# A change to a kernel

A Trainium2 kernel in Tile. Each change is traced through the code before it is run; then its result is given, and at the end why.

## The inputs

From the reference program:

~~~python
D_MODEL = 2048
BATCH = 1
SEQ = 256
DEPTH = 1
MEM_LEN = 256
MIX_W = D_MODEL
LRU_W = MIX_W // 4
LRU_BLOCKS = 4
LRU_CONV = 4
LRU_C = 8.0
ML_W = 3 * MIX_W // 8
ML_HEADS = 4
ML_DH = ML_W // ML_HEADS
ML_QKV_BLOCK = 4
ML_CONV = 4
ML_CHUNK = 128
MO_W = MIX_W - LRU_W - ML_W
MO_HEADS = 6
MO_DH = MO_W // MO_HEADS
MOBA_BLOCK = 256
MOBA_TOPK = 3
MOBA_Q_CHUNK = 16
XA_HEADS = 4
XA_DH = 128
XA_W = XA_HEADS * XA_DH
RMS_EPS = 1e-6
LN_EPS = 1e-5
NEG_INF = -1e30
SPLIT_SIZES = (LRU_W, LRU_W, ML_W, ML_W, ML_W, ML_HEADS, ML_HEADS, MO_W, MO_W, MO_W, MO_W)
IN_COLS = sum(SPLIT_SIZES)
SPLIT_POINTS = tuple(int(v) for v in np.cumsum(SPLIT_SIZES)[:-1])
kernel_name = "hybrid_lru_mlstm_moba_block"
~~~

The reference program's inputs, by name, type and shape:

~~~text
x: float32 [1, 256, 2048]
mem: float32 [1, 256, 2048]
mix_norm_g: float32 [1, 2048]
w_in: float32 [1, 2048, 6408]
lru_conv_w: float32 [1, 4, 512]
lru_conv_b: float32 [1, 512]
lru_wa: float32 [1, 4, 128, 128]
lru_ba: float32 [1, 512]
lru_wx: float32 [1, 4, 128, 128]
lru_bx: float32 [1, 512]
lru_lambda: float32 [1, 512]
ml_conv_w: float32 [1, 4, 768]
ml_conv_b: float32 [1, 768]
ml_wq: float32 [1, 192, 4, 4]
ml_wk: float32 [1, 192, 4, 4]
ml_wv: float32 [1, 192, 4, 4]
ml_bi: float32 [1, 4]
ml_bf: float32 [1, 4]
ml_norm_g: float32 [1, 768]
w_out: float32 [1, 2048, 2048]
xa_norm_g: float32 [1, 2048]
mem_norm_g: float32 [1, 2048]
xa_wq: float32 [1, 2048, 512]
xa_wkv: float32 [1, 2048, 1024]
xa_wo: float32 [1, 512, 2048]
final_norm_g: float32 [2048]
~~~

## The kernel

This version passes the check below.

~~~python
from collections import deque
from contextlib import ExitStack
import concourse.bass as bass
import concourse.tile as tile
from concourse import mybir
from concourse._compat import with_exitstack
from concourse.masks import make_identity
F32 = mybir.dt.float32
F32R = mybir.dt.float32r
AF = mybir.ActivationFunctionType
OP = mybir.AluOpType
AX = mybir.AxisListType
PSUM = bass.MemoryType.PSUM
T = 256
D = 2048
NK = D // 128
ML_DH = 192
RMS_EPS = 1e-6
LN_EPS = 1e-5
SLOPES = [0.25, 0.0625, 0.015625, 0.00390625, 0.5, 0.125]
DH_SCALE = 128 ** -0.5
ML_SCALE = ML_DH ** -0.5
O_LX, O_LZ, O_U, O_O, O_Z, O_IF, O_Q, O_K, O_V, O_MZ = (
    0, 512, 1024, 1792, 2560, 3328, 3336, 4104, 4872, 5640)
def _cols(*starts):
    return [(s, 128) for s in starts]
def _t(off, *tiles):
    return [off + 128 * i for i in tiles]
GROUPS = [
    ("lx", "w_in", "W", "x", _cols(*_t(O_LX, 0, 1, 2, 3))),
    ("u0", "w_in", "W", "x", _cols(*_t(O_U, 0, 1, 2, 3))),
    ("u1", "w_in", "W", "x", _cols(*_t(O_U, 4, 5), *_t(O_LZ, 0, 1))),
    ("o0", "w_in", "X", "x", [(O_O, 384), (O_IF, 8)]),
    ("o1", "w_in", "X", "x", [(O_O + 384, 384)]),
    ("q0", "w_in", "W", "x", _cols(*_t(O_LZ, 2, 3), *_t(O_Q, 0, 1))),
    ("q1", "w_in", "W", "x", _cols(*_t(O_Q, 2, 3, 4, 5))),
    ("k0", "w_in", "W", "x", _cols(*_t(O_K, 0, 1, 2, 3))),
    ("k1", "w_in", "W", "x", _cols(*_t(O_K, 4, 5), *_t(O_Z, 0, 1))),
    ("z0", "w_in", "W", "x", _cols(*_t(O_Z, 2, 3, 4, 5))),
    ("v0", "w_in", "X", "x", [(O_V, 384)]),
    ("v1", "w_in", "X", "x", [(O_V + 384, 384)]),
    ("z1", "w_in", "W", "x", _cols(*_t(O_MZ, 0, 1, 2, 3))),
    ("z2", "w_in", "W", "x", _cols(*_t(O_MZ, 4, 5))),
    ("out0", "w_out", "X", "y", [(0, 512)]),
    ("out1", "w_out", "X", "y", [(512, 512)]),
    ("out2", "w_out", "X", "y", [(1024, 512)]),
    ("out3", "w_out", "X", "y", [(1536, 512)]),
    ("ck", "xa_wkv", "W", "m", _cols(0, 128, 256, 384)),
    ("cq", "xa_wq", "W", "h", _cols(0, 128, 256, 384)),
    ("cv", "xa_wkv", "X", "m", [(512, 512)]),
    ("wo0", "xa_wo", "X", "c", [(0, 512)]),
    ("wo1", "xa_wo", "X", "c", [(512, 512)]),
    ("wo2", "xa_wo", "X", "c", [(1024, 512)]),
    ("wo3", "xa_wo", "X", "c", [(1536, 512)]),
]
VEC = [("mix_g", 16), ("xa_g", 16), ("mem_g", 16), ("cw", 16), ("cb", 4), ("ba", 4), ("bx", 4),
       ("lam", 4), ("mcw", 24), ("mcb", 6), ("ng", 6), ("wq", 24), ("wk", 96), ("wv", 24), ("bif", 8)]
VO = {}
_n = 0
for _name, _w in VEC:
    VO[_name] = _n
    _n += _w
NV = _n
def _chunks():
    out, off = [], 0
    for g, (name, mat, kind, act, cols) in enumerate(GROUPS):
        n = sum(c for _, c in cols)
        nk = 4 if mat == "xa_wo" else NK
        kc = 4 if n <= 256 else 2
        for j in range(nk // kc):
            out.append((g, j, kc, n, off))
            off += kc * 128 * n
    return out, off
CHUNKS, WS_SIZE = _chunks()
@with_exitstack
def kernel_body(ctx: ExitStack, tc: tile.TileContext, xT, memT, x, mem, ws, vec_d, lw_d, fg_d, out):
    nc = tc.nc
    V, S, P, G = nc.vector, nc.scalar, nc.tensor, nc.gpsimd
    cst = ctx.enter_context(tc.tile_pool(name="cst", bufs=1))
    acts = ctx.enter_context(tc.tile_pool(name="acts", bufs=8))
    wraw = ctx.enter_context(tc.tile_pool(name="wraw", bufs=4))
    whl = ctx.enter_context(tc.tile_pool(name="whl", bufs=6))
    wk = ctx.enter_context(tc.tile_pool(name="wk", bufs=1))
    bdp = ctx.enter_context(tc.tile_pool(name="bdp", bufs=2))
    sm = ctx.enter_context(tc.tile_pool(name="sm", bufs=1))
    accp = ctx.enter_context(tc.tile_pool(name="accp", bufs=4, space=PSUM))
    psp = ctx.enter_context(tc.tile_pool(name="psp", bufs=4, space=PSUM))
    ctx.enter_context(tc.manual_schedule())
    RAW_BUFS, SPLIT_AHEAD, WARM = 4, 4, 4
    nps = [0]
    def ps():
        nps[0] += 1
        return psp.tile([128, 512], F32, tag="ps", name=f"ps{nps[0]}")
    def big(tag, *shape):
        n = 1
        for s in shape:
            n *= s
        t = wk.tile([128, 1556], F32, tag=f"w{tag}", name=f"w{tag}")
        v = t[:, :n]
        if len(shape) == 2:
            v = v.rearrange("p (a b) -> p a b", a=shape[0])
        elif len(shape) == 3:
            v = v.rearrange("p (a b c) -> p a b c", a=shape[0], b=shape[1])
        return v
    def small(name, *shape):
        t = sm.tile([128, *shape], F32, name=name, tag=name)
        return t
    def tt(out, a, b, op):
        V.tensor_tensor(out, a, b, op)
    def stt(out, a, s, b, op0, op1):
        V.scalar_tensor_tensor(out, a, s, b, op0=op0, op1=op1)
    raw, hi_w, lo_w = {}, {}, {}
    vec = cst.tile([128, NV], F32, name="vec")
    def vc(name, i, n=1):
        return vec[:, VO[name] + i:VO[name] + i + n]
    def load(i, part=(0, 1)):
        if i >= len(CHUNKS):
            return
        g, j, kc, n, off = CHUNKS[i]
        if i not in raw:
            raw[i] = wraw.tile([128, 1024], F32, tag="raw", name=f"raw{i}")
        r = raw[i]
        if i < 2:
            for kk in part:
                nc.sync.dma_start(r[:, kk * n:kk * n + n], bass.AP(tensor=ws.tensor, offset=ws.offset + off + kk * n,
                                                                  ap=[[2 * n, 128], [1, n]]))
            return
        nc.sync.dma_start(r[:, :kc * n], bass.AP(tensor=ws.tensor, offset=ws.offset + off,
                                                 ap=[[kc * n, 128], [1, kc * n]]))
    def split(i, part=(0, 1)):
        if i >= len(CHUNKS):
            return
        g, j, kc, n, off = CHUNKS[i]
        r = raw[i]
        if i in hi_w:
            h, l = hi_w[i], lo_w[i]
        else:
            h = whl.tile([128, 1024], F32R, tag="wh", name=f"wh{i}")
            l = whl.tile([128, 1024], F32R, tag="wl", name=f"wl{i}")
        if i < 2:
            for kk in part:
                sl = slice(kk * n, (kk + 1) * n)
                S.activation(h[:, sl], r[:, sl], AF.Copy)
                tt(l[:, sl], r[:, sl], h[:, sl].bitcast(F32), OP.subtract)
        elif GROUPS[g][0] == "cq":
            for kk in range(2):
                sl = slice(kk * n, (kk + 1) * n)
                gk = vc("xa_g", 2 * j + kk)
                S.activation(h[:, sl], r[:, sl], AF.Copy, scale=gk)
                stt(l[:, sl], r[:, sl], gk, h[:, sl].bitcast(F32), OP.mult, OP.subtract)
        else:
            S.activation(h[:, :kc * n], r[:, :kc * n], AF.Copy)
            tt(l[:, :kc * n], r[:, :kc * n], h[:, :kc * n].bitcast(F32), OP.subtract)
        hi_w[i], lo_w[i] = h, l
    act_hi = {"x": [None] * 8, "y": [None] * 8, "m": [None] * 8, "h": [None] * 8, "c": [None] * 2}
    act_lo = {"x": [None] * 8, "y": [None] * 8, "m": [None] * 8, "h": [None] * 8, "c": [None] * 2}
    def act_pair(which, j):
        tag = "y" if which in "ym" else "x"
        h = acts.tile([128, 512], F32R, tag="h" + tag, name=f"ah_{which}{j}")
        l = acts.tile([128, 512], F32R, tag="l" + tag, name=f"al_{which}{j}")
        act_hi[which][j], act_lo[which][j] = h, l
        return h, l
    staged = {}
    def stage_load(which, src, j, part=(0, 2)):
        k0, k1 = part
        if j % 3 == 0 and k0 == 0:
            staged["big"] = big({"x": (5, 6, 7), "m": (5, 6, 9)}[which][j // 3], 3, 2, 256)
        t = staged["big"][:, j % 3]
        staged[which, j] = t
        nc.sync.dma_start(t[:, k0:k1], src[:, 2 * j + k0:2 * j + k1, :])
    def stage_split(which, gname, j, part=(0, 2)):
        t = staged[which, j]
        h, l = act_pair(which, j) if part[0] == 0 else (act_hi[which][j], act_lo[which][j])
        for kk in range(*part):
            sl = slice(kk * 256, kk * 256 + 256)
            gk = vc(gname, 2 * j + kk)
            if which == "x" and j < 2:
                V.tensor_scalar(h[:, sl], t[:, kk, :], gk, None, op0=OP.mult)
            else:
                S.activation(h[:, sl], t[:, kk, :], AF.Copy, scale=gk)
            stt(l[:, sl], t[:, kk, :], gk, h[:, sl].bitcast(F32), OP.mult, OP.subtract)
    def split_pair(which, j, src):
        h, l = act_pair(which, j)
        S.activation(h, src, AF.Copy)
        tt(l, src, h.bitcast(F32), OP.subtract)
    acc = {}
    def mm(i):
        g, j, kc, n, off = CHUNKS[i]
        name, mat, kind, act, cols = GROUPS[g]
        h, l = hi_w.pop(i), lo_w.pop(i)
        if j == 0:
            acc[g] = [accp.tile([128, 512], F32, tag="acc", name=f"acc_{name}{b}") for b in range(2)]
        a = acc[g]
        for kk in range(kc):
            k = kc * j + kk
            xh, xl = act_hi[act][k // 2], act_lo[act][k // 2]
            first, last, b = k == 0, k == NK - 1, k % 2 * 256
            if kind == "W":
                mv_h, mv_l = xh[:, b:b + 256], xl[:, b:b + 256]
                for m in range(n // 128):
                    o = a[m // 2][:, (m % 2) * 256:(m % 2) * 256 + 256]
                    sl = slice(kk * n + m * 128, kk * n + m * 128 + 128)
                    P.matmul(o, h[:, sl], mv_h, start=first and m % 2 == 0, stop=False, skip_group_check=True)
                    P.matmul(o, h[:, sl], mv_l, start=False, stop=False, skip_group_check=True)
                    if i:
                        P.matmul(o, l[:, sl], mv_h, start=False, stop=last, skip_group_check=True)
                for m in range(n // 128 if i == 0 else 0):
                    o = a[m // 2][:, (m % 2) * 256:(m % 2) * 256 + 256]
                    sl = slice(kk * n + m * 128, kk * n + m * 128 + 128)
                    P.matmul(o, l[:, sl], mv_h, start=False, stop=False, skip_group_check=True)
            else:
                mh, ml = h[:, kk * n:kk * n + n], l[:, kk * n:kk * n + n]
                for t in range(2):
                    if name == "cv" and j == 7:
                        continue
                    o = a[t][:, :n]
                    sl = slice(b + t * 128, b + t * 128 + 128)
                    P.matmul(o, xh[:, sl], mh, start=first, stop=False)
                    P.matmul(o, xh[:, sl], ml, start=False, stop=False)
                    P.matmul(o, xl[:, sl], mh, start=False, stop=last)
        if name == "cv" and j == 7:
            for t in range(2):
                for kk in range(2):
                    sl = slice(kk * 256 + t * 128, kk * 256 + t * 128 + 128)
                    P.matmul(a[t], xh[:, sl], h[:, kk * n:kk * n + n], start=False, stop=False)
                    P.matmul(a[t], xh[:, sl], l[:, kk * n:kk * n + n], start=False, stop=False)
                    P.matmul(a[t], xl[:, sl], h[:, kk * n:kk * n + n], start=False, stop=kk == 1)
    warm = small("warm", 2)
    V.memset(warm, 0.0)
    S.activation(warm, warm, AF.Copy)
    load(0, (0,))
    stage_load("x", xT, 0, (0, 1))
    nc.scalar.dma_start(vec, vec_d)
    stage_load("x", xT, 0, (1, 2))
    load(0, (1,))
    for j in range(1, 3):
        stage_load("x", xT, j)
        load(j)
    ones = cst.tile([128, 256], F32, name="ones")
    V.memset(ones, 1.0)
    p = ps()
    for _ in range(WARM):
        P.matmul(p[:, :256], ones[:, :128], ones, start=True, stop=True)
    ident = cst.tile([128, 128], F32, name="ident")
    make_identity(nc, ident)
    lw = big(9, 8, 128)
    def iota_dist(tile_ap, base):
        n = tile_ap.shape[-1]
        G.iota(tile_ap, pattern=[[-1, n]], base=base, channel_multiplier=1, allow_small_or_imprecise_dtypes=True)
        G.affine_select(tile_ap, tile_ap, pattern=[[-1, n]], compare_op=OP.is_ge, fill=1e32, base=base,
                        channel_multiplier=1)
    dmask = cst.tile([128, 32, 4], F32, name="dmask")
    bd = {}
    def expand(name, blk):
        t = bdp.tile([128, 6, 128], F32, name=f"bd_{name}", tag="bd")
        bd[name] = t
        for c in range(6):
            G.tensor_tensor(t[:, c, :].rearrange("p (b o) -> p b o", o=4), dmask,
                            blk(c)[:, None, :].to_broadcast([128, 32, 4]), OP.mult)
    def late_consts():
        G.memset(dmask, 1.0)
        G.affine_select(dmask, dmask, pattern=[[-4, 32], [0, 4]], compare_op=OP.is_ge, fill=0.0, base=0,
                        channel_multiplier=1)
        G.affine_select(dmask, dmask, pattern=[[4, 32], [0, 4]], compare_op=OP.is_ge, fill=0.0, base=3,
                        channel_multiplier=-1)
        qk, tmp = small("wqk", 6, 4), small("wqk_t", 6, 4)
        wq = vc("wq", 0, 24).rearrange("p (c o) -> p c o", o=4)
        wk_ = vc("wk", 0, 96).rearrange("p (c d o) -> p c d o", d=4, o=4)
        for o in range(4):
            dst = tmp if o else qk
            G.tensor_tensor(dst, wk_[:, :, :, o], wq[:, :, o:o + 1].to_broadcast([128, 6, 4]), OP.mult)
            if o:
                G.tensor_tensor(qk, qk, tmp, OP.add)
        expand("qk", lambda c: qk[:, c, :])
        expand("v", lambda c: vc("wv", 4 * c, 4))
    half = small("half", 8)
    V.memset(half, -0.5)
    def rstd_of(out_t, ssq, n, eps):
        V.tensor_scalar(out_t, ssq, 1.0 / n, eps, op0=OP.mult, op1=OP.add)
        w = out_t.shape[-1]
        G.tensor_tensor(out_t, out_t, half[:, :w], OP.pow)
    def log1p(out_t, e, name):
        n = e.shape[-1]
        s, q, s2 = small(name + "_s", n), small(name + "_q", n), small(name + "_s2", n)
        V.tensor_scalar(q, e, 2.0, None, op0=OP.add)
        V.reciprocal(q, q)
        tt(s, e, q, OP.mult)
        tt(s2, s, s, OP.mult)
        V.tensor_scalar(q, s2, 1.0 / 15.0, None, op0=OP.mult)
        for c in (13, 11, 9, 7, 5, 3):
            stt(q, q, 1.0 / c, s2, OP.add, OP.mult)
        stt(q, q, 1.0, s, OP.add, OP.mult)
        V.tensor_scalar(out_t, q, 2.0, None, op0=OP.mult)
    sp8, nsp8 = small("sp8", 4), small("nsp8", 4)
    def softplus_lam():
        lam = vc("lam", 0, 4)
        e, m = small("sp_e", 4), small("sp_m", 4)
        stt(e, lam, -1.0, lam, OP.mult, OP.max)
        S.activation(e, e, AF.Exp, scale=-1.0)
        log1p(sp8, e, "sp")
        V.tensor_scalar(m, lam, -1.0, 0.0, op0=OP.mult, op1=OP.max)
        tt(sp8, sp8, m, OP.add)
        V.tensor_scalar(sp8, sp8, 8.0, None, op0=OP.mult)
        V.tensor_scalar(nsp8, sp8, -1.0, None, op0=OP.mult)
    rstd = {}
    rrow = {}
    sq = {}
    def square(which, j):
        t = staged[which, j]
        if j == 0:
            sq[which] = small("mask", 512)
            S.activation(sq[which], t.rearrange("p a b -> p (a b)"), AF.Square)
        else:
            q = small("yt", 512)
            S.activation(q, t.rearrange("p a b -> p (a b)"), AF.Square)
            G.tensor_tensor(sq[which], sq[which], q, OP.add)
        if j == 7:
            G.tensor_tensor(sq[which][:, :256], sq[which][:, :256], sq[which][:, 256:], OP.add)
    def stats(which):
        p = ps()
        for t in range(2):
            P.matmul(p[:, t:t + 1], sq[which][:, t * 128:t * 128 + 128], ones[:, 0:1], start=True, stop=True)
        r = small(f"rstd_{which}", 2)
        rstd[which] = r
        rstd_of(r, p[:, 0:2], D, RMS_EPS)
        d = small("yt", 512)[:, :256].rearrange("p (a b) -> p a b", a=2)
        for t in range(2):
            V.tensor_scalar(d[:, t, :], ident, r[:, t:t + 1], None, op0=OP.mult)
        yield
        p = ps()
        P.matmul(p[:, :256], ones[:, :128], d.rearrange("p a b -> p (a b)"), start=True, stop=True)
        rr = small("rrow", 256)
        rrow[which] = rr
        S.activation(rr, p[:, :256], AF.Copy)
    def rb(which):
        return rrow[which][:, None, :].to_broadcast([128, 2, 256])
    def bank(a, b):
        return a[b].rearrange("p (a b) -> p a b", a=2)
    L = {}
    def lru_evac(a):
        xp = big(1, 4, 259)
        L["xp"] = xp
        V.memset(xp[:, :, 0:3], 0.0)
        for b in range(2):
            tt(xp[:, 2 * b:2 * b + 2, 3:259], bank(a, b), rb("x"), OP.mult)
        yield
    def lru_core():
        xp = L["xp"]
        xc = big(2, 4, 256)
        for c in range(4):
            S.activation(xc[:, c, :], xp[:, c, 0:256], AF.Identity, scale=vc("cw", 4 * c), bias=vc("cb", c))
            for j in range(1, 4):
                stt(xc[:, c, :], xp[:, c, j:j + 256], vc("cw", 4 * c + j), xc[:, c, :], OP.mult, OP.add)
            yield
        r, ig = big(3, 4, 256), big(4, 4, 256)
        for c in range(4):
            p = ps()
            P.matmul(p[:, :256], lw[:, c, :], xc[:, c, :], start=True, stop=True)
            P.matmul(p[:, 256:], lw[:, 4 + c, :], xc[:, c, :], start=True, stop=True)
            S.activation(r[:, c, :], p[:, :256], AF.Sigmoid, bias=vc("ba", c))
            S.activation(ig[:, c, :], p[:, 256:], AF.Sigmoid, bias=vc("bx", c))
            if c % 2:
                yield
        aa, th = big(5, 4, 256), big(6, 4, 256)
        for c in range(4):
            S.activation(aa[:, c, :], r[:, c, :], AF.Exp, scale=nsp8[:, c:c + 1])
            S.activation(th[:, c, :], r[:, c, :], AF.Tanh, scale=sp8[:, c:c + 1])
            if c % 2:
                yield
        tt(r, aa, aa, OP.mult)
        yield
        stt(th, r, 1.0, th, OP.add, OP.mult)
        yield
        S.activation(th, th, AF.Sqrt)
        tt(ig, ig, xc, OP.mult)
        yield
        tt(ig, th, ig, OP.mult)
        yield
        for c in range(4):
            V.tensor_tensor_scan(r[:, c, :], aa[:, c, :], ig[:, c, :], 0.0, op0=OP.mult, op1=OP.add)
        L["h"] = r
        yield
    def silu_evac(dst, a, b):
        tt(dst, bank(a, b), rb("x"), OP.mult)
        S.activation(dst, dst, AF.Silu)
    def lru_z(a, b, c):
        if c == 0:
            L["sz"] = big(1, 4, 256)
        silu_evac(L["sz"][:, c:c + 2, :], a, b)
        yield
    def lru_y():
        for j in range(2):
            yt = small("yt", 512)
            tt(yt, L["h"][:, 2 * j:2 * j + 2, :].rearrange("p a b -> p (a b)"),
               L["sz"][:, 2 * j:2 * j + 2, :].rearrange("p a b -> p (a b)"), OP.mult)
            split_pair("y", j, yt)
            yield
    M = {}
    def u_evac(a, b, c):
        if c == 0:
            M["u"] = big(7, 6, 259)
            V.memset(M["u"][:, :, 0:3], 0.0)
        tt(M["u"][:, c:c + 2, 3:259], bank(a, b), rb("x"), OP.mult)
        yield
    def ml_conv():
        u, uc = M["u"], big(8, 6, 256)
        M["uc"] = uc
        for c in range(6):
            S.activation(uc[:, c, :], u[:, c, 0:256], AF.Identity, scale=vc("mcw", 4 * c), bias=vc("mcb", c))
            for j in range(1, 4):
                stt(uc[:, c, :], u[:, c, j:j + 256], vc("mcw", 4 * c + j), uc[:, c, :], OP.mult, OP.add)
            yield
        for c in range(0, 6, 2):
            S.activation(uc[:, c:c + 2, :], uc[:, c:c + 2, :], AF.Silu)
        yield HARD
        yield HARD
    def o_evac(a, part):
        if part == 0:
            M["o"] = big(9, 2, 768)
            M["if"] = small("if", 2, 8)
            for t in range(2):
                stt(M["if"][:, t, :], a[t][:, 384:392], rstd["x"][:, t:t + 1], vc("bif", 0, 8), OP.mult, OP.add)
        for t in range(2):
            S.activation(M["o"][:, t, part * 384:part * 384 + 384], a[t][:, :384], AF.Sigmoid,
                         scale=rstd["x"][:, t:t + 1])
        yield
    def ml_gates():
        iff = M["if"]
        lf, e = small("lf", 8), small("lf_e", 8)
        f = iff[:, :, 4:8]
        e3 = e.rearrange("p (a b) -> p a b", a=2)
        lf3 = lf.rearrange("p (a b) -> p a b", a=2)
        stt(e3, f, -1.0, f, OP.mult, OP.max)
        S.activation(e, e, AF.Exp, scale=-1.0)
        log1p(lf, e, "lf")
        stt(lf3, f, 0.0, lf3, OP.min, OP.subtract)
        cmask = small("mask", 512)[:, :384]
        M["mask"] = cmask
        G.memset(cmask, 0.0)
        for sl, n in ((slice(0, 256), 256), (slice(256, 384), 128)):
            G.affine_select(cmask[:, sl], cmask[:, sl], pattern=[[1, n]], compare_op=OP.is_ge, fill=-1e30, base=0,
                            channel_multiplier=-1)
        w = big(6, 6, 256)[:4]
        sel = w[:, 4:6, :].rearrange("p a (b c) -> p (a b) c", b=2)
        M["sel"] = sel
        G.memset(sel, 1.0)
        for h in range(4):
            G.affine_select(sel[:, h, :], sel[:, h, :], pattern=[[0, 128]], compare_op=OP.is_equal, fill=0.0,
                            base=-h, channel_multiplier=1)
        yield HARD
        yield HARD
        p = ps()
        for t in range(2):
            P.transpose(p[:4, t * 128:t * 128 + 128], lf3[:, t, :], ident)
            P.transpose(p[:4, 256 + t * 128:256 + t * 128 + 128], iff[:, t, 0:4], ident)
        cb, av, cm, ncm = (w[:, i, :] for i in range(4))
        V.tensor_tensor_scan(cb, ones[:4, :], p[:4, 0:256], 0.0, op0=OP.mult, op1=OP.add)
        tt(av, p[:4, 256:512], cb, OP.subtract)
        V.tensor_tensor_scan(cm, ones[:4, :], av, 0.0, op0=OP.mult, op1=OP.max)
        V.tensor_scalar(ncm, cm, -1.0, None, op0=OP.mult)
        tt(cb, ncm, cb, OP.subtract)
        M["ncm"] = ncm
        yield HARD
        p = ps()
        for t in range(2):
            P.transpose(p[:, t * 8:t * 8 + 4], av[:, t * 128:t * 128 + 128], ident[:4, :4])
            P.transpose(p[:, t * 8 + 4:t * 8 + 8], cb[:, t * 128:t * 128 + 128], ident[:4, :4])
        p3 = p[:, :16].rearrange("p (a b) -> p a b", a=2)
        acol, enb = small("acol", 2, 4), small("enb", 2, 4)
        V.tensor_copy(acol, p3[:, :, 0:4])
        S.activation(enb, p3[:, :, 4:8], AF.Exp)
        M["acol"], M["enb"] = acol, enb
        yield HARD
    def ml_qkv():
        u, uc = M["u"], M["uc"]
        qT, v = big(2, 6, 256), big(4, 2, 4, 193)
        M["q"], M["v"] = qT, v
        V.memset(v[:, :, :, 192:193], 1.0)
        for c in range(0, 6, 2):
            p = ps()
            for cc in range(2):
                P.matmul(p[:, cc * 256:cc * 256 + 256], bd["qk"][:, c + cc, :], uc[:, c + cc, :], start=True, stop=True)
            S.activation(qT[:, c:c + 2, :], p.rearrange("p (a b) -> p a b", a=2), AF.Copy, scale=ML_SCALE)
            yield
        for t in range(2):
            for hp in range(2):
                p = ps()
                for c in range(3):
                    P.matmul(p[:, c * 128:c * 128 + 128], u[:, 3 * hp + c, 3 + t * 128:3 + t * 128 + 128],
                             bd["v"][:, 3 * hp + c, :], start=True, stop=True)
                S.activation(v[:, t, 2 * hp:2 * hp + 2, 0:192], p[:, :384].rearrange("p (a b) -> p a b", a=2), AF.Copy)
            yield
    FULL = [0, 2, 3, 5]
    HALF = [(1, 0), (1, 64), (4, 0), (4, 64)]
    def ml_heads():
        qT, kT, v = M["q"], M["uc"], M["v"]
        acol, ncm, cmask = M["acol"], M["ncm"], M["mask"]
        hh = big(3, 2, 768)
        M["h"] = hh
        E, Sp, PT, ND = {}, {}, {}, {}
        def scores(h):
            pn = ps()
            P.matmul(pn[:, :256], M["sel"][:, h, :], ncm, start=True, stop=True)
            e = small(f"mo_l{h % 3}", 384)
            E[h] = e
            stt(e[:, :256], pn[:, :256], acol[:, 0, h:h + 1], cmask[:, :256], OP.add, OP.add)
            stt(e[:, 256:], pn[:, 128:256], acol[:, 1, h:h + 1], cmask[:, 256:], OP.add, OP.add)
            S.activation(e, e, AF.Exp)
            p = ps()
            f, (hf, b) = FULL[h], HALF[h]
            for sl, s0, j0 in ((slice(0, 256), 0, 0), (slice(256, 384), 128, 128)):
                P.matmul(p[:, sl], kT[:, f, s0:s0 + 128], qT[:, f, j0:256], start=True, stop=False)
                P.matmul(p[:, sl], kT[b:b + 64, hf, s0:s0 + 128], qT[b:b + 64, hf, j0:256], start=False, stop=True)
            tt(e, p[:, :384], e, OP.mult)
        def values(h):
            e = E[h]
            for t in range(2):
                if h % 2 == 0:
                    ND[t] = ps()
                o = ND[t][:, (h % 2) * 193:(h % 2) * 193 + 193]
                P.matmul(o, e[:, t * 128:t * 128 + 128], v[:, 0, h, :], start=True, stop=t == 0)
                if t:
                    P.matmul(o, e[:, 256:384], v[:, 1, h, :], start=False, stop=True)
        def outputs(hp):
            for t in range(2):
                nd = ND[t][:, :386].rearrange("p (a b) -> p a b", a=2)
                rd = small("ml_rd", 2)
                tt(rd, nd[:, :, 192], M["enb"][:, t, 2 * hp:2 * hp + 2], OP.max)
                stt(rd, nd[:, :, 192], -1.0, rd, OP.mult, OP.max)
                V.reciprocal(rd, rd)
                for hh_ in range(2):
                    h = 2 * hp + hh_
                    sl = slice(h * 192, h * 192 + 192)
                    stt(hh[:, t, sl], nd[:, hh_, 0:192], rd[:, hh_:hh_ + 1], M["o"][:, t, sl], OP.mult, OP.mult)
        for n in range(6):
            if n < 4:
                scores(n)
            yield
            if 1 <= n <= 4:
                values(n - 1)
            yield
            if n in (2, 4):
                outputs(n // 2 - 1)
            yield
    def ml_norm():
        hh = M["h"]
        mv, rs = small("ml_mv", 8, 2), small("ml_rs", 8)
        for t in range(2):
            for h in range(4):
                st = small("ml_st", 6)
                V.bn_stats(st, hh[:, t, h * 192:h * 192 + 192])
                V.bn_aggr(mv[:, 4 * t + h, :], st)
            yield
        V.tensor_scalar(rs, mv[:, :, 1], LN_EPS, None, op0=OP.add)
        G.tensor_tensor(rs, rs, half[:, :8], OP.pow)
        yield
        for t in range(2):
            for h in range(4):
                sl = slice(h * 192, h * 192 + 192)
                i = 4 * t + h
                V.tensor_scalar(hh[:, t, sl], hh[:, t, sl], mv[:, i, 0:1], rs[:, i:i + 1], op0=OP.subtract, op1=OP.mult)
            yield
        hT = big(8, 6, 256)
        M["hT"] = hT
        for c in range(0, 6, 2):
            p = ps()
            for cc in range(2):
                for t in range(2):
                    P.transpose(p[:, cc * 256 + t * 128:cc * 256 + t * 128 + 128],
                                hh[:, t, (c + cc) * 128:(c + cc) * 128 + 128], ident)
            for cc in range(2):
                S.activation(hT[:, c + cc, :], p[:, cc * 256:cc * 256 + 256], AF.Copy, scale=vc("ng", c + cc))
            yield
    def ml_z(a, b, c):
        if c == 0:
            M["sz"] = big(6, 6, 256)
        silu_evac(M["sz"][:, c:c + 2, :], a, b)
        yield
    def ml_y():
        src, sz = M["hT"], M["sz"]
        for j in range(3):
            yt = small("yt", 512)
            tt(yt, src[:, 2 * j:2 * j + 2, :].rearrange("p a b -> p (a b)"),
               sz[:, 2 * j:2 * j + 2, :].rearrange("p a b -> p (a b)"), OP.mult)
            split_pair("y", 2 + j, yt)
            yield
    B = {}
    def qk_evac(which, tag, a, b, c):
        if c == 0:
            B[which] = big(tag, 6, 256)
        tt(B[which][:, c:c + 2, :], bank(a, b), rb("x"), OP.mult)
        yield
    def v_evac(a, part):
        if part == 0:
            B["v"] = big(9, 2, 768)
        for t in range(2):
            S.activation(B["v"][:, t, part * 384:part * 384 + 384], a[t][:, :384], AF.Copy, scale=rstd["x"][:, t:t + 1])
        yield
    def mo_heads():
        q, k, v = B["q"], B["k"], B["v"]
        dist = small("mask", 512)[:, :384]
        iota_dist(dist[:, :128], 0)
        iota_dist(dist[:, 128:], 128)
        oT = big(1, 6, 256)
        B["o"] = oT
        Lg, PT = {}, {}
        def scores(h):
            p = ps()
            P.matmul(p[:, 0:128], q[:, h, 0:128], k[:, h, 0:128], start=True, stop=True)
            P.matmul(p[:, 128:384], q[:, h, 128:256], k[:, h, :], start=True, stop=True)
            l = small(f"mo_l{h % 3}", 384)
            Lg[h] = l
            stt(l, dist, -SLOPES[h] / DH_SCALE, p[:, :384], OP.mult, OP.add)
            mx, sm_ = small(f"mo_mx{h % 3}", 2), small(f"mo_sm{h % 3}", 2)
            V.reduce_max(mx[:, 0:1], l[:, 0:128], axis=AX.X)
            V.reduce_max(mx[:, 1:2], l[:, 128:384], axis=AX.X)
            V.tensor_scalar(mx, mx, -DH_SCALE, None, op0=OP.mult)
            for t, sl in ((0, slice(0, 128)), (1, slice(128, 384))):
                S.activation(l[:, sl], l[:, sl], AF.Exp, scale=DH_SCALE, bias=mx[:, t:t + 1], accum_out=sm_[:, t:t + 1])
            V.reciprocal(sm_, sm_)
            for t, sl in ((0, slice(0, 128)), (1, slice(128, 384))):
                V.tensor_scalar(l[:, sl], l[:, sl], sm_[:, t:t + 1], None, op0=OP.mult)
        def transposes(h):
            l = Lg[h]
            p = ps()
            for i in range(3):
                P.transpose(p[:, i * 128:i * 128 + 128], l[:, i * 128:i * 128 + 128], ident)
            pt = small(f"mo_p{h % 3}", 384)
            PT[h] = pt
            S.activation(pt, p[:, :384], AF.Copy)
        def values(h):
            pt = PT[h]
            p = ps()
            vs = slice(h * 128, h * 128 + 128)
            P.matmul(p[:, 0:256], v[:, 0, vs], pt[:, 0:256], start=True, stop=False, skip_group_check=True)
            P.matmul(p[:, 128:256], v[:, 1, vs], pt[:, 256:384], start=False, stop=True, skip_group_check=True)
            V.tensor_copy(oT[:, h, :], p[:, 0:256])
        for n in range(10):
            if n >= 4:
                values(n - 4)
            if 2 <= n <= 7:
                transposes(n - 2)
            if n < 6:
                scores(n)
            yield
    def mo_z(a, b, c):
        if c == 0:
            B["sz"] = big(2, 6, 256)
        silu_evac(B["sz"][:, c:c + 2, :], a, b)
        yield
    def mo_y(j0, j1):
        for j in range(j0, j1):
            yt = small("yt", 512)
            tt(yt, B["o"][:, 2 * j:2 * j + 2, :].rearrange("p a b -> p (a b)"),
               B["sz"][:, 2 * j:2 * j + 2, :].rearrange("p a b -> p (a b)"), OP.mult)
            split_pair("y", 5 + j, yt)
            yield
    X1 = {}
    XT_TAGS = (3, 4, 7, 8)
    ssq1 = small("ssq1", 2, 4)
    def x1_load(g):
        X1[g] = big(XT_TAGS[g], 2, 512)
        nc.sync.dma_start(X1[g], bass.AP(tensor=x.tensor, offset=x.offset + g * 512,
                                         ap=[[D, 128], [128 * D, 2], [1, 512]]))
        yield
    def x1_evac(a, g):
        t1 = X1[g]
        for t in range(2):
            tt(t1[:, t, :], a[t], t1[:, t, :], OP.add)
            junk = small("yt", 512)
            S.activation(junk, t1[:, t, :], AF.Square, accum_out=ssq1[:, t, g:g + 1])
        yield
        for j in range(2):
            p = ps()
            for kk in range(2):
                for t in range(2):
                    P.transpose(p[:, kk * 256 + t * 128:kk * 256 + t * 128 + 128],
                                t1[:, t, (2 * j + kk) * 128:(2 * j + kk) * 128 + 128], ident)
            split_pair("h", 2 * g + j, p)
            yield
    def x1_rstd():
        r = small("rstd_1", 2)
        rstd["1"] = r
        V.reduce_sum(r, ssq1, axis=AX.X)
        rstd_of(r, r, D, RMS_EPS)
        yield
    C = {}
    def ck_evac(a):
        C["k"] = big(1, 4, 256)
        for b in range(2):
            tt(C["k"][:, 2 * b:2 * b + 2, :], bank(a, b), rb("m"), OP.mult)
        yield
    def cq_evac(a):
        qT = big(2, 4, 256)
        for b in range(2):
            S.activation(qT[:, 2 * b:2 * b + 2, :], bank(a, b), AF.Copy)
        sc, nsc = small("ca_sc", 2), small("ca_nsc", 2)
        V.tensor_scalar(sc, rstd["1"], DH_SCALE, None, op0=OP.mult)
        V.tensor_scalar(nsc, rstd["1"], -DH_SCALE, None, op0=OP.mult)
        yield
        pr = [big(6, 4, 256), big(9, 4, 256)]
        for t in range(2):
            mx, sm_ = small(f"ca_mx{t}", 4), small(f"ca_sm{t}", 4)
            for hp in range(2):
                p = ps()
                for hh_ in range(2):
                    h = 2 * hp + hh_
                    P.matmul(p[:, hh_ * 256:hh_ * 256 + 256], qT[:, h, t * 128:t * 128 + 128], C["k"][:, h, :],
                             start=True, stop=True)
                V.reduce_max(mx[:, 2 * hp:2 * hp + 2], p.rearrange("p (a b) -> p a b", a=2), axis=AX.X)
                V.tensor_scalar(mx[:, 2 * hp:2 * hp + 2], mx[:, 2 * hp:2 * hp + 2], nsc[:, t:t + 1], None, op0=OP.mult)
                for hh_ in range(2):
                    h = 2 * hp + hh_
                    S.activation(pr[t][:, h, :], p[:, hh_ * 256:hh_ * 256 + 256], AF.Exp, scale=sc[:, t:t + 1],
                                 bias=mx[:, h:h + 1], accum_out=sm_[:, h:h + 1])
            V.reciprocal(sm_, sm_)
            for h in range(4):
                V.tensor_scalar(pr[t][:, h, :], pr[t][:, h, :], sm_[:, h:h + 1], None, op0=OP.mult)
            yield
        C["pT"] = [big(2, 4, 2, 128), big(5, 4, 2, 128)]
        for t in range(2):
            for hp in range(2):
                p = ps()
                for i in range(4):
                    h, m = 2 * hp + i // 2, i % 2
                    P.transpose(p[:, i * 128:i * 128 + 128], pr[t][:, h, m * 128:m * 128 + 128], ident)
                S.activation(C["pT"][t][:, 2 * hp:2 * hp + 2, :, :].rearrange("p a b c -> p (a b c)"), p, AF.Copy)
            yield
    def cv_out(a):
        v = [wk.tile([128, 512], F32, tag=f"w{i}", name=f"cv{i}") for i in (6, 1)]
        S.activation(v[0], a[0], AF.Copy, scale=rstd["m"][:, 0:1])
        V.tensor_scalar(v[1], a[1], rstd["m"][:, 1:2], None, op0=OP.mult)
        C["oh"], C["ol"] = [], []
        pv = [ps(), ps()]
        for t in range(2):
            for h in range(4):
                P.matmul(pv[t][:, h * 128:h * 128 + 128], v[0][:, h * 128:h * 128 + 128], C["pT"][t][:, h, 0, :],
                         start=h == 0, stop=False, skip_group_check=True)
        for t in range(2):
            p = pv[t]
            for h in range(4):
                P.matmul(p[:, h * 128:h * 128 + 128], v[1][:, h * 128:h * 128 + 128], C["pT"][t][:, h, 1, :],
                         start=False, stop=True, skip_group_check=True)
            oh, ol = act_pair("c", t)
            S.activation(oh, p, AF.Copy)
            tt(ol, p, oh.bitcast(F32), OP.subtract)
            C["oh"].append(oh)
            C["ol"].append(ol)
    ssq2 = small("ssq2", 2, 5)
    fgt = []
    XG = {}
    def fg_load(tags):
        for i, tag in enumerate(tags):
            t = big(tag, 1024)
            fgt.append(t)
            nc.sync.dma_start(t, bass.AP(tensor=fg_d.tensor, offset=fg_d.offset + i * 1024, ap=[[0, 128], [1, 1024]]))
    def wo_unit(first, g, t, parts=1):
        w = 512 // parts
        xg = acts.tile([128, 512], F32, tag="hy", name=f"xg{g}{t}")
        XG[g, t] = xg
        for c in range(parts):
            p = ps()[:, :w]
            for h in range(4):
                i = first + 2 * g + h // 2
                hw, lw_ = hi_w[i], lo_w[i]
                sl, n = slice(h * 128, h * 128 + 128), (h % 2) * 512 + c * w
                P.matmul(p, C["oh"][t][:, sl], hw[:, n:n + w], start=h == 0, stop=False)
                P.matmul(p, C["oh"][t][:, sl], lw_[:, n:n + w], start=False, stop=False)
                P.matmul(p, C["ol"][t][:, sl], hw[:, n:n + w], start=False, stop=h == 3)
            cs = slice(c * w, c * w + w)
            x1 = X1[g][:, t, cs]
            tt(x1, p, x1, OP.add)
            S.activation(p, x1, AF.Square, accum_out=ssq2[:, t, g + c:g + c + 1])
            if g == 3 and c == parts - 1:
                part = small(f"rstd_2{t}", 1)
                V.reduce_sum(part, ssq2[:, t, 0:g + c], axis=AX.X)
                V.tensor_scalar(part, part, 1.0 / D, RMS_EPS, op0=OP.mult, op1=OP.add)
                rstd[f"2{t}"] = part
            gc = (g % 2) * 512 + c * w
            tt(xg[:, cs], x1, fgt[g // 2][:, gc:gc + w], OP.mult)
    def final(t):
        r = rstd[f"2{t}"]
        stt(r, ssq2[:, t, 3 + t:4 + t], 1.0 / D, r, OP.mult, OP.add)
        G.tensor_tensor(r, r, half[:, :1], OP.pow)
        for g in range(4):
            x1 = XG[g, t]
            if g % 2:
                S.activation(x1, x1, AF.Copy, scale=r)
                nc.sync.dma_start(out[t * 128:t * 128 + 128, g * 512:g * 512 + 512], x1)
            else:
                V.tensor_scalar(x1, x1, r, None, op0=OP.mult)
                nc.sync.dma_start(out[t * 128:t * 128 + 128, g * 512:g * 512 + 512], x1)
    queue = deque()
    def bg(*gens):
        queue.extend(gens)
    def urgent(*gens):
        for g in reversed(gens):
            queue.appendleft(g)
    HARD = True
    def step(n=1):
        while queue and n > 0:
            try:
                if next(queue[0]):
                    return
                n -= 1
            except StopIteration:
                queue.popleft()
    def drain():
        while queue:
            step()
    def idle(n):
        for _ in range(n):
            yield
    def mem_stats():
        for j in range(10):
            if j < 8:
                stage_load("m", memT, j)
            if j >= 2:
                square("m", j - 2)
            yield
        yield from idle(2)
        yield from stats("m")
    def call(f, *args):
        f(*args)
        return
        yield
    def done(name, a):
        if name == "lx":
            bg(idle(4), stats("x"), lru_evac(a), call(softplus_lam), lru_core())
        elif name == "u0":
            urgent(u_evac(a, 0, 0), u_evac(a, 1, 2))
        elif name == "u1":
            urgent(u_evac(a, 0, 4), lru_z(a, 1, 0))
            bg(ml_conv(), ml_qkv())
        elif name == "o0":
            urgent(o_evac(a, 0))
            bg(ml_gates())
        elif name == "o1":
            urgent(o_evac(a, 1))
        elif name == "q0":
            urgent(lru_z(a, 0, 2), qk_evac("q", 7, a, 1, 0))
            bg(lru_y(), ml_heads())
        elif name == "q1":
            urgent(qk_evac("q", 7, a, 0, 2), qk_evac("q", 7, a, 1, 4))
        elif name == "k0":
            urgent(qk_evac("k", 5, a, 0, 0), qk_evac("k", 5, a, 1, 2))
            bg(ml_norm())
        elif name == "k1":
            urgent(qk_evac("k", 5, a, 0, 4), ml_z(a, 1, 0))
        elif name == "v0":
            urgent(v_evac(a, 0))
        elif name == "v1":
            urgent(v_evac(a, 1))
            bg(mo_heads())
        elif name == "z0":
            urgent(ml_z(a, 0, 2), ml_z(a, 1, 4))
            bg(ml_y())
        elif name == "z1":
            urgent(mo_z(a, 0, 0), mo_z(a, 1, 2))
            bg(mo_y(0, 2))
        elif name == "z2":
            urgent(mo_z(a, 0, 4))
            bg(mo_y(2, 3), x1_load(0), x1_load(1), x1_load(2), x1_load(3), mem_stats())
        elif name.startswith("out"):
            g = int(name[3])
            urgent(x1_evac(a, g))
            if g == 3:
                bg(x1_rstd())
        elif name == "ck":
            urgent(ck_evac(a))
        elif name == "cq":
            urgent(cq_evac(a))
        elif name == "cv":
            C["acc"] = a
    first_wo = next(i for i, c in enumerate(CHUNKS) if GROUPS[c[0]][0] == "wo0")
    NS = first_wo
    for j in range(2):
        for kk in range(2):
            stage_split("x", "mix_g", j, (kk, kk + 1))
            split(j, (kk,))
    for j in range(3, 8):
        stage_load("x", xT, j)
        if j < 6:
            load(j)
    nl, nsx, nsp, nsq = 6, 2, 2, 0
    for i in range(NS):
        while nsx < 8 and nsx <= i + 2:
            stage_split("x", "mix_g", nsx)
            nsx += 1
        while nsp <= min(i + SPLIT_AHEAD, max(i + 2, 2 * i - 2)):
            split(nsp)
            nsp += 1
            while nl < nsp + RAW_BUFS:
                load(nl)
                nl += 1
        mm(i)
        if i == 0:
            late_consts()
        if i == 3:
            nc.sync.dma_start(lw, lw_d)
        while nsq < 8 and nsq < i - 1:
            square("x", nsq)
            nsq += 1
        g, j, kc = CHUNKS[i][:3]
        if GROUPS[g][0] == "out3":
            stage_split("m", "mem_g", j)
        if (j + 1) * kc == NK:
            done(GROUPS[g][0], acc.pop(g))
        step()
    drain()
    cv_out(C["acc"])
    fg_load((1, 9))
    while nsp < first_wo + 6:
        split(nsp)
        nsp += 1
        load(nl)
        nl += 1
    wo_unit(first_wo, 0, 0)
    wo_unit(first_wo, 0, 1)
    while nsp < len(CHUNKS):
        split(nsp)
        nsp += 1
    for g in range(1, 4):
        wo_unit(first_wo, g, 0)
    final(0)
    for g in range(1, 4):
        wo_unit(first_wo, g, 1, 2 if g == 3 else 1)
    final(1)
def kernel(**inputs):
    import numpy as np
    import concourse.bacc as bacc
    from concourse.bass_utils import run_bass_kernel_spmd
    a = {k: np.asarray(v) for k, v in inputs.items()}
    x, mem = a["x"][0], a["mem"][0]
    def tok_t(m):
        return np.ascontiguousarray(m.T.reshape(NK, 128, T).transpose(1, 0, 2))
    mats = {k: a[k][0] for k in ("w_in", "w_out", "xa_wq", "xa_wkv", "xa_wo")}
    parts = []
    for name, mat, kind, act, cols in GROUPS:
        w = np.concatenate([mats[mat][:, s:s + c] for s, c in cols], axis=1)
        n = w.shape[1]
        w = w.reshape(-1, 4 if n <= 256 else 2, 128, n).transpose(0, 2, 1, 3)
        parts.append(w.reshape(-1))
    ws = np.concatenate(parts)
    def col(v):
        return v.reshape(-1, 128).T
    def taps(w):
        return w.T.reshape(-1, 128, 4).transpose(1, 0, 2).reshape(128, -1)
    def blocks(w):
        return w.reshape(6, 128, 4).transpose(1, 0, 2).reshape(128, 24)
    vec = np.concatenate([
        col(a["mix_norm_g"][0]), col(a["xa_norm_g"][0]), col(a["mem_norm_g"][0]),
        taps(a["lru_conv_w"][0]), col(a["lru_conv_b"][0]), col(a["lru_ba"][0]), col(a["lru_bx"][0]),
        col(a["lru_lambda"][0]), taps(a["ml_conv_w"][0]), col(a["ml_conv_b"][0]), col(a["ml_norm_g"][0]),
        blocks(a["ml_wq"][0]),
        np.repeat(a["ml_wk"][0].reshape(6, 32, 16), 4, axis=1).transpose(1, 0, 2).reshape(128, 96),
        blocks(a["ml_wv"][0]),
        np.tile(np.concatenate([a["ml_bi"][0], a["ml_bf"][0]])[None, :], (128, 1))], axis=1)
    lw = np.concatenate([a["lru_wa"][0], a["lru_wx"][0]], axis=0).transpose(1, 0, 2)
    arrays = {"xT": tok_t(x), "memT": tok_t(mem), "x": x, "mem": mem, "ws": ws, "vec": vec, "lw": lw,
              "fg": a["final_norm_g"]}
    arrays = {k: np.ascontiguousarray(v) for k, v in arrays.items()}
    nc = bacc.Bacc("TRN2", target_bir_lowering=False, num_devices=1)
    aps = [nc.dram_tensor(k, v.shape, F32, kind="ExternalInput").ap() for k, v in arrays.items()]
    out = nc.dram_tensor("out", (T, D), F32, kind="ExternalOutput").ap()
    with tile.TileContext(nc) as tc:
        kernel_body(tc, *aps, out)
    r = run_bass_kernel_spmd(nc, [arrays], core_ids=[0])
    return r.results[0]["out"].reshape(1, T, D)
~~~

## The check

Each version is built for the chip and then run in the instruction-level simulator with its race detector on. The run must end, and the outputs must be finite and agree with the reference within bounds. A version can fail by a data race, a semaphore race, a deadlock, NaN or inf, wrong values, a read of memory that it has not written, or a refusal by the build. The simulator fills memory that was never written with NaN and refuses most reads of bytes that still belong to an earlier tile. Tile gives a tile its slot at its first write; tiles of one tag take their slots in the order in which the code first writes them, while other ready work may be reordered; a deadlock over slots is found when the kernel is built. The race detector takes semaphore waits and drains, with what follows from them, as order. Queue order serves between TensorE's matmuls and transposes, except in the row-tile case below; on another engine it does not order a compute instruction's write after an earlier compute instruction's read, whatever the distance. It also counts as data races, when nothing orders them, two engines on one PSUM bank and 32-partition quadrant, reads included; two matmuls from different row tiles of one tiling mode into one bank and quadrant; and two Pool instructions in which different Q7 cores both read or both write the same 16 partitions, the cores being counted from each operand's start partition. A wait on an engine's compute instruction covers its earlier compute instructions. Most reads of SBUF or PSUM bytes last written under another tensor's name are refused, padding included.

## Change 1, to the kernel above

~~~diff
--- before.py
+++ after.py
@@ -83,6 +83,7 @@
     wk = ctx.enter_context(tc.tile_pool(name="wk", bufs=1))
     bdp = ctx.enter_context(tc.tile_pool(name="bdp", bufs=2))
     sm = ctx.enter_context(tc.tile_pool(name="sm", bufs=1))
+    selp = ctx.enter_context(tc.tile_pool(name="selp", bufs=1))
     accp = ctx.enter_context(tc.tile_pool(name="accp", bufs=4, space=PSUM))
     psp = ctx.enter_context(tc.tile_pool(name="psp", bufs=4, space=PSUM))
     ctx.enter_context(tc.manual_schedule())
@@ -440,13 +441,17 @@
         for sl, n in ((slice(0, 256), 256), (slice(256, 384), 128)):
             G.affine_select(cmask[:, sl], cmask[:, sl], pattern=[[1, n]], compare_op=OP.is_ge, fill=-1e30, base=0,
                             channel_multiplier=-1)
-        w = big(6, 6, 256)[:4]
-        sel = w[:, 4:6, :].rearrange("p a (b c) -> p (a b) c", b=2)
+        w = big(6, 4, 256)[:4]
+        sel = selp.tile([128, 4, 128], F32R, name="sel")
+        ones_r = ones[:, :128]
         M["sel"] = sel
-        G.memset(sel, 1.0)
         for h in range(4):
-            G.affine_select(sel[:, h, :], sel[:, h, :], pattern=[[0, 128]], compare_op=OP.is_equal, fill=0.0,
+            G.affine_select(sel[:, h, :], ones_r, pattern=[[0, 128]], compare_op=OP.is_equal, fill=0.0,
                             base=-h, channel_multiplier=1)
+        nrow = [selp.tile([128, 256], F32R, name=f"nrow{i}") for i in range(2)]
+        for r in nrow:
+            G.memset(r.bitcast(F32), 0.0)
+        M["nrow"] = nrow
         yield HARD
         yield HARD
         p = ps()
@@ -459,7 +464,9 @@
         V.tensor_tensor_scan(cm, ones[:4, :], av, 0.0, op0=OP.mult, op1=OP.max)
         V.tensor_scalar(ncm, cm, -1.0, None, op0=OP.mult)
         tt(cb, ncm, cb, OP.subtract)
-        M["ncm"] = ncm
+        nh, nl = (r[:4, :] for r in M["nrow"])
+        V.tensor_copy(nh, ncm)
+        tt(nl, ncm, nh.bitcast(F32), OP.subtract)
         yield HARD
         p = ps()
         for t in range(2):
@@ -473,14 +480,25 @@
         yield HARD
     def ml_qkv():
         u, uc = M["u"], M["uc"]
-        qT, v = big(2, 6, 256), big(4, 2, 4, 193)
+        qT, v = big(2, 4, 256), big(4, 2, 4, 193)
         M["q"], M["v"] = qT, v
+        qh = selp.tile([128, 4, 256], F32, name="qh")
+        M["qh"] = qh
+        for i in range(4):
+            G.memset(qh[64 - 64 * (i % 2):128 - 64 * (i % 2), i, :], 0.0)
         V.memset(v[:, :, :, 192:193], 1.0)
         for c in range(0, 6, 2):
             p = ps()
             for cc in range(2):
                 P.matmul(p[:, cc * 256:cc * 256 + 256], bd["qk"][:, c + cc, :], uc[:, c + cc, :], start=True, stop=True)
-            S.activation(qT[:, c:c + 2, :], p.rearrange("p (a b) -> p a b", a=2), AF.Copy, scale=ML_SCALE)
+            for cc in range(2):
+                pc = p[:, cc * 256:cc * 256 + 256]
+                if c + cc in (1, 4):
+                    for i in range(2):
+                        r = slice(64 * i, 64 * i + 64)
+                        S.activation(M["qh"][r, (c + cc) // 3 * 2 + i, :], pc[r], AF.Copy, scale=ML_SCALE)
+                else:
+                    S.activation(qT[:, FULL.index(c + cc), :], pc, AF.Copy, scale=ML_SCALE)
             yield
         for t in range(2):
             for hp in range(2):
@@ -491,26 +509,27 @@
                 S.activation(v[:, t, 2 * hp:2 * hp + 2, 0:192], p[:, :384].rearrange("p (a b) -> p a b", a=2), AF.Copy)
             yield
     FULL = [0, 2, 3, 5]
-    HALF = [(1, 0), (1, 64), (4, 0), (4, 64)]
+    HALF = [1, 1, 4, 4]
     def ml_heads():
-        qT, kT, v = M["q"], M["uc"], M["v"]
-        acol, ncm, cmask = M["acol"], M["ncm"], M["mask"]
+        qT, qh, kT, v = M["q"], M["qh"], M["uc"], M["v"]
+        acol, cmask = M["acol"], M["mask"]
         hh = big(3, 2, 768)
         M["h"] = hh
         E, Sp, PT, ND = {}, {}, {}, {}
         def scores(h):
             pn = ps()
-            P.matmul(pn[:, :256], M["sel"][:, h, :], ncm, start=True, stop=True)
+            for i in range(2):
+                P.matmul(pn[:, :256], M["sel"][:, h, :], M["nrow"][i], start=i == 0, stop=i == 1)
             e = small(f"mo_l{h % 3}", 384)
             E[h] = e
             stt(e[:, :256], pn[:, :256], acol[:, 0, h:h + 1], cmask[:, :256], OP.add, OP.add)
             stt(e[:, 256:], pn[:, 128:256], acol[:, 1, h:h + 1], cmask[:, 256:], OP.add, OP.add)
             S.activation(e, e, AF.Exp)
             p = ps()
-            f, (hf, b) = FULL[h], HALF[h]
+            f, hf = FULL[h], HALF[h]
             for sl, s0, j0 in ((slice(0, 256), 0, 0), (slice(256, 384), 128, 128)):
-                P.matmul(p[:, sl], kT[:, f, s0:s0 + 128], qT[:, f, j0:256], start=True, stop=False)
-                P.matmul(p[:, sl], kT[b:b + 64, hf, s0:s0 + 128], qT[b:b + 64, hf, j0:256], start=False, stop=True)
+                P.matmul(p[:, sl], kT[:, f, s0:s0 + 128], qT[:, h, j0:256], start=True, stop=False)
+                P.matmul(p[:, sl], kT[:, hf, s0:s0 + 128], qh[:, h, j0:256], start=False, stop=True)
             tt(e, p[:, :384], e, OP.mult)
         def values(h):
             e = E[h]
@@ -960,7 +979,7 @@
     arrays = {"xT": tok_t(x), "memT": tok_t(mem), "x": x, "mem": mem, "ws": ws, "vec": vec, "lw": lw,
               "fg": a["final_norm_g"]}
     arrays = {k: np.ascontiguousarray(v) for k, v in arrays.items()}
-    nc = bacc.Bacc("TRN2", target_bir_lowering=False, num_devices=1)
+    nc = bacc.Bacc("TRN2", target_bir_lowering=False, num_devices=1, dynamic_dma_scratch_size=2048)
     aps = [nc.dram_tensor(k, v.shape, F32, kind="ExternalInput").ap() for k, v in arrays.items()]
     out = nc.dram_tensor("out", (T, D), F32, kind="ExternalOutput").ap()
     with tile.TileContext(nc) as tc:
~~~

### Trace

1. Hunks in order.
 - Pool `selp`, bufs=1, in SBUF.
 - `ml_gates`: `w` shrinks to four rows. `sel` becomes a 128-partition F32R tile filled by four Pool `affine_select`s reading `ones`. Two F32R `nrow` tiles are zeroed by Pool through a float32 bitcast.
 - `ml_gates` later: `ncm` is split into `nh` and `nl` on Vector.
 - `ml_qkv`: `qT` shrinks to four planes. `qh` [128,4,256] is half zeroed by Pool at start partitions 64 and 0 and half filled by ScalarE.
 - `ml_heads`: `HALF` holds plane numbers; the `sel` product is two F32R matmuls and the half-tile matmul takes K=128.
 - `dynamic_dma_scratch_size=2048`.

2. Space. Bytes per partition before: `cst` 3136, `acts` 4·8·2048 = 65536, `wraw` 16384, `whl` 49152, `wk` 9·6240 = 56160, `bdp` 6144, `sm` about 16000 (`mask`, `yt`, `rrow`, six 1536-byte tiles, and some fifty padded to 32). That is about 212500 against about 208 KiB. Added: `sel` 2048, `nrow` 2·1024, `qh` 4096, together 8192. If the scratch falls from the 16 KiB that the Trainium skill's SBUF page reserves to 2 KiB, 14336 bytes come free. About 220700 against about 227200 leaves some 6.5 KB. No DMA is issued from `G`, so the smaller scratch starves nothing.

3. Do `nrow0` and `nrow1` share one slot? They carry distinct `name=` values and no tag. `vec`, `ones`, `ident` and `dmask` in `cst` are likewise named without a tag and live together with bufs=1, but there the variable and the name agree, so they do not decide what a name alone does in a comprehension. With the explicit name as tag there are two slots. This remains a small residual doubt, not a finding.

4. `sel` values. For h=0 the condition is p − 0 == 0, for h=3 it is p − 3 == 0; the 1.0 of `ones` is kept there and 0.0 is filled elsewhere. All 128 partitions of all four planes are written, under the name `sel`. `ones` was written by `V.memset(ones, 1.0)` long before. Rows 4 to 127 are zero, so they add nothing.

5. `nrow` values. `G.memset(r.bitcast(F32), 0.0)` covers 128×256 of each, then `V.tensor_copy(nh, ncm)` and `tt(nl, ncm, nh.bitcast(F32), OP.subtract)` write rows 0 to 3. `ncm` is `w[:, 3, :]`, inside the four rows of `big(6, 4, 256)`. Pool to Vector on the same bytes is a dependency Tile follows. The product is 1.0·hi + 1.0·lo with `start=i == 0, stop=i == 1`: one group of 256 columns in one bank. Both operands are F32R, as in `mm`. The local `nl` does not touch the outer counter, since `ml_gates` assigns its own.

6. `qT` and `qh` indices. c=0: plane 0 goes to `FULL.index(0)` = 0; plane 1 is a half, index 1//3·2+i = 0 and 1, rows 0:64 and 64:128. c=2: planes 2 and 3 go to 1 and 2. c=4: plane 4 gives 4//3·2+i = 2 and 3; plane 5 goes to 3. Reads: head 1 takes `kT[:, 2]` with `qT[:, 1]` and `kT[:, 1]` with `qh[:, 1]`. Old head 1 was plane 2 and rows 64 to 127 of plane 1: equal, provided rows 0:64 of `qh[:, 1]` are zero.

7. Are they? `G.memset(qh[64 - 64 * (i % 2):128 - 64 * (i % 2), i, :], 0.0)` gives i=0 rows 64:128, i=1 rows 0:64, i=2 rows 64:128, i=3 rows 0:64. ScalarE fills the other half of each plane. Every byte is written and the sums are right. `pc[r]` starts at the same partition as its output. The K=64 matmuls at row 64 are gone, so row tiles no longer enter here.

8. Neighbours of those memsets on Pool. Every other printed Pool operand starts at partition 0, among them `dmask`, the `expand` products, `sq`, the `pow`s, `cmask`, `sel`, `nrow`. The memsets for i=0 and i=2 start at partition 64 and are the first to do so. With cores counted from the operand's start, core 0 writes partitions 64 to 79, core 1 writes 80 to 95, up to core 3 at 112 to 127. In a full-height Pool instruction core 4 writes 64 to 79. The check counts two Pool instructions in which different cores both write the same 16 partitions as a data race, unless ordered.

9. Which full-height Pool writes stand close? `done("u1")` queues `ml_conv(), ml_qkv()` and `done("o0")` queues `ml_gates()` behind them. So after the four memsets the next Pool work queued is `G.memset(cmask, 0.0)`: core 4 on 64 to 79. Before them stand the `square` adds and the `pow` of `rstd_of`, also full height.

10. Does a wait separate them? `qh` is a fresh slot of `selp`, first written here, so the memsets have no earlier user of that slot to wait for. `cmask` takes the `mask` slot, whose earlier user `sq["x"]` was read by Pool and by the `stats` matmuls; a wait on those matmuls covers work before `qh` and not the memsets. The bytes of `qh` and `cmask` differ. ScalarE or TensorE may wait on Pool for `qh`, but nothing makes the `cmask` memset wait on them.

11. Does Pool's queue order close it? The Trainium skill's GPSIMD page says consecutive Pool instructions are no barrier between cores: each core starts the next once its own share is done. Core 4 has no share of the 64-partition memset, so it may begin `cmask` while core 0 still writes partition 64. Queue order does not close this.

12. Among themselves the memsets are harmless: i=0 and i=1 cover disjoint halves, and i=0 and i=2 use the same cores on the same rows.

13. Weighing. Values, indices, initialisation and space hold. The `nrow` tags and Pool's F32R output are small build doubts. The strongest finding is the pair `G.memset(qh[64:128, 2, :])` and `G.memset(cmask, 0.0)`: core 0 and core 4 both write partitions 64 to 79 with no printed semaphore between. No printed wait orders it on any schedule, since the order is the manual one. The remaining doubt is whether the detector wants common bytes as well. The forecast is a data race on Pool.

Verdict before the run: it fails with a data race (chance of passing: 36 in 100).

### Result

The version passed the check. It also gave the right result on a Trainium2 chip.

## Why change 1 passed

A near version read memory that it had not written, or went out of bounds:

~~~text
RuntimeError: Attempt to read data for sbuf tensor w2_1454 (id: 206) accessed memory that's potentially conflicting with
  - w2_726 (line 99, id: 115)
~~~

From that version to this one:

~~~diff
--- before.py
+++ after.py
@@ -499,5 +499,5 @@
                         S.activation(M["qh"][r, (c + cc) // 3 * 2 + i, :], pc[r], AF.Copy, scale=ML_SCALE)
                 else:
-                    S.activation(qT[:, (c + cc) // 2 + (c + cc) // 5, :], pc, AF.Copy, scale=ML_SCALE)
+                    S.activation(qT[:, FULL.index(c + cc), :], pc, AF.Copy, scale=ML_SCALE)
             yield
         for t in range(2):
~~~

The place most easily broken is the repacking of `qT` from six planes to four. `big(2, 4, 256)` reuses tag `w2`, so any plane left unwritten still belongs to an earlier tile. `FULL = [0, 2, 3, 5]`, and `qT[:, FULL.index(c + cc), :]` sends planes 0, 2, 3, 5 to 0, 1, 2, 3. `scores(h)` then reads `qT[:, h, j0:256]` with `kT[:, FULL[h], ...]`, so writer and reader use one table.

The near version's `(c + cc) // 2 + (c + cc) // 5` gives 0, 1, 1, 3. Plane 3 overwrites plane 2's data and slot 2 is never written, so head 2's read meets old bytes. The message fits: a read of `w2_1454`, likely this `qT`, conflicts with `w2_726`, likely `xc = big(2, 4, 256)`.

The planes in `qh` hold by complement: ScalarE fills `r = slice(64 * i, 64 * i + 64)` and Pool zeroes the other half, so the extra rows of the K=128 product add only zeros. This part comes from the code; the message concerns `qT` alone.

The trace in hindsight. Step 13's forecast was wrong. It rests on step 10's claim that nothing makes the `cmask` memset wait, which the printed code does not prove, because Tile generates the semaphores. The core counts of step 8, the order of step 9 and the queue-order point of step 11 stand. Step 13 took "core 0 and core 4 both write partitions 64 to 79" as enough, while admitting a doubt "whether the detector wants common bytes as well". The GPSIMD page's own example is a Pool instruction that reads partitions another core wrote in the preceding one; the check's rule names partitions and does not mention bytes.

Step 10 itself noted "The bytes of `qh` and `cmask` differ". Each byte of `qh` is written by Pool at most once, and no Pool instruction reads `qh`; its readers are the matmuls. So no two cores share data there. Why the detector passed the pair is not shown: it may want common bytes, or a wait that Tile generated may order the two. The check's rule asks for no common bytes, so the disjoint bytes of `qh` and `cmask` do not explain the pass.

Step 6 did the deciding recount correctly, and step 7's zero halves are right.

To carry over. When a tile's planes are repacked into a reused slot, list the destination index for every source plane and check that the indices are distinct and cover every plane read. Two Q7 cores on the same 16 partitions remain a real hazard on trn2, but where Tile generates the semaphores, the absence of a printed wait does not prove that the two Pool instructions are unordered.
